# Stick-breaking attention in the mixer: order of the value and triangle events, and order of the matmuls inside the triangle event

A Trainium2 kernel in raw Bass, reviewed for correctness before it was run.

## The reference

~~~python
import jax, jax.numpy as jnp
from jax import lax
import numpy as np
D_MODEL = 1024
BATCH = 1
SEQ = 512
DEPTH = 1
CHUNK = 64
SG_BLOCK = 128
A_WIDTH = 1024
A_GROUPS = 8
A_GROUP_DIM = A_WIDTH // A_GROUPS
B_WIDTH = 1024
B_GROUPS = 8
CONV_WIDTH = 3
D_FF = 4 * D_MODEL
N_BRANCHES = 2
EPS = 1e-6
IN_COLS = 2 * A_WIDTH + 3 * B_WIDTH + N_BRANCHES * D_MODEL
def rmsnorm(x, g):
    xf = x.astype(jnp.float32)
    y = xf * lax.rsqrt(jnp.mean(xf * xf, axis=-1, keepdims=True) + EPS)
    return (y * g.astype(jnp.float32)).astype(x.dtype)
def chunk_mask():
    c = jnp.arange(SG_BLOCK) // CHUNK
    return c[None, :] <= c[:, None]
def spatial_gating(u, v, w_s, b_s):
    bsz, s, _ = v.shape
    vb = v.reshape(bsz, s // SG_BLOCK, SG_BLOCK, A_GROUPS, A_GROUP_DIM)
    w = jnp.where(chunk_mask()[None], w_s, jnp.zeros_like(w_s))
    mixed = jnp.einsum('gij,bnjgc->bnigc', w, vb) + b_s.T[None, None, :, :, None]
    return u * mixed.reshape(bsz, s, A_WIDTH)
def causal_dwconv(z, w):
    s = z.shape[1]
    zp = jnp.pad(z, ((0, 0), (CONV_WIDTH - 1, 0), (0, 0)))
    y = w[0] * zp[:, 0:s]
    for k in range(1, CONV_WIDTH):
        y = y + w[k] * zp[:, k:k + s]
    return y
def first_inputs(seed: int = 0) -> dict:
    key = jax.random.key(seed)
    ks = jax.random.split(key, 16)
    f32 = jnp.float32
    nrm = lambda k, shape, scale: jax.random.normal(k, shape, f32) * scale
    return {
        "x": nrm(ks[0], (BATCH, SEQ, D_MODEL), 1.0),
        "norm_mix_g": 1.0 + nrm(ks[1], (DEPTH, D_MODEL), 0.1),
        "w_in": nrm(ks[2], (DEPTH, D_MODEL, IN_COLS), D_MODEL ** -0.5),
        "b_gate": nrm(ks[3], (DEPTH, N_BRANCHES * D_MODEL), 0.01),
        "norm_v_g": 1.0 + nrm(ks[4], (DEPTH, A_WIDTH), 0.1),
        "w_s": nrm(ks[5], (DEPTH, A_GROUPS, SG_BLOCK, SG_BLOCK), SG_BLOCK ** -0.5),
        "b_s": 1.0 + nrm(ks[6], (DEPTH, A_GROUPS, SG_BLOCK), 0.1),
        "conv_w": nrm(ks[7], (DEPTH, CONV_WIDTH, B_WIDTH), CONV_WIDTH ** -0.5),
        "w_proj_a": nrm(ks[8], (DEPTH, A_WIDTH, D_MODEL), A_WIDTH ** -0.5),
        "w_proj_b": nrm(ks[9], (DEPTH, B_WIDTH, D_MODEL), B_WIDTH ** -0.5),
        "w_out": nrm(ks[10], (DEPTH, D_MODEL, D_MODEL), D_MODEL ** -0.5),
        "norm_ff_g": 1.0 + nrm(ks[11], (DEPTH, D_MODEL), 0.1),
        "w_ff1": nrm(ks[12], (DEPTH, D_MODEL, D_FF), D_MODEL ** -0.5),
        "w_ff2": nrm(ks[13], (DEPTH, D_FF, D_MODEL), D_FF ** -0.5),
        "norm_final_g": 1.0 + nrm(ks[14], (D_MODEL,), 0.1),
    }
def first_block(x, norm_mix_g, w_in, b_gate, norm_v_g, w_s, b_s, conv_w, w_proj_a, w_proj_b,
              w_out, norm_ff_g, w_ff1, w_ff2, norm_final_g):
    split_at = [A_WIDTH, 2 * A_WIDTH, 2 * A_WIDTH + B_WIDTH, 2 * A_WIDTH + 2 * B_WIDTH,
                2 * A_WIDTH + 3 * B_WIDTH, 2 * A_WIDTH + 3 * B_WIDTH + D_MODEL]
    for l in range(DEPTH):
        h = rmsnorm(x, norm_mix_g[l])
        proj = jnp.einsum('bsd,dc->bsc', h, w_in[l])
        u, v, bg, cg, xs, ga, gb = jnp.split(proj, split_at, axis=-1)
        ga = ga + b_gate[l, :D_MODEL]
        gb = gb + b_gate[l, D_MODEL:]
        u = jax.nn.gelu(u, approximate=False)
        v = rmsnorm(jax.nn.gelu(v, approximate=False), norm_v_g[l])
        a = spatial_gating(u, v, w_s[l], b_s[l])
        c = bg * causal_dwconv(cg * xs, conv_w[l])
        m = (jax.nn.sigmoid(ga) * jnp.einsum('bsc,cd->bsd', a, w_proj_a[l])
             + jax.nn.sigmoid(gb) * jnp.einsum('bsc,cd->bsd', c, w_proj_b[l]))
        x = x + jnp.einsum('bsd,de->bse', m, w_out[l])
        hf = rmsnorm(x, norm_ff_g[l])
        z = jax.nn.relu(jnp.einsum('bsd,df->bsf', hf, w_ff1[l]))
        x = x + jnp.einsum('bsf,fd->bsd', z * z, w_ff2[l])
    return rmsnorm(x, norm_final_g)
Q_BLOCK = 128
SB_HEAD_DIM = 64
SB_HEADS = (D_MODEL // 2) // SB_HEAD_DIM
SB_WIDTH = SB_HEADS * SB_HEAD_DIM
GLA_HEADS = 4
GLA_DV = (D_MODEL // 2) // GLA_HEADS
GLA_DK = GLA_DV // 2
GLA_VWIDTH = GLA_HEADS * GLA_DV
GLA_KWIDTH = GLA_HEADS * GLA_DK
GLA_GATE_RANK = 16
GLA_TAU = 16.0
MIX_WIDTH = SB_WIDTH + GLA_VWIDTH
D_FF_2 = 2816
N_MOD = 6
IN_SPLITS = (SB_WIDTH, SB_WIDTH, SB_WIDTH,
             GLA_KWIDTH, GLA_KWIDTH, GLA_VWIDTH,
             GLA_VWIDTH, GLA_GATE_RANK)
IN_WIDTH = sum(IN_SPLITS)
def rms_norm(x, gain):
    xf = x.astype(jnp.float32)
    n = xf * lax.rsqrt(jnp.mean(xf * xf, axis=-1, keepdims=True) + EPS)
    return (n * gain.astype(jnp.float32)).astype(x.dtype)
def modulate(h, shift, scale):
    return h * (1 + scale[:, None, :]) + shift[:, None, :]
def stick_breaking_attention(q, k, v):
    B, S, H, d = q.shape
    q = q.transpose(0, 2, 1, 3)
    k = k.transpose(0, 2, 1, 3)
    v = v.transpose(0, 2, 1, 3)
    scale = d ** -0.5
    outs = []
    for i in range(S // Q_BLOCK):
        start = i * Q_BLOCK
        end = start + Q_BLOCK
        qb = q[:, :, start:end]
        kb = k[:, :, :end]
        vb = v[:, :, :end]
        z = jnp.einsum('bhqd,bhkd->bhqk', qb, kb).astype(jnp.float32) * scale
        t_pos = start + jnp.arange(Q_BLOCK)
        s_pos = jnp.arange(end)
        mask = s_pos[None, :] < t_pos[:, None]
        log_one_minus = jnp.where(mask, jax.nn.log_sigmoid(-z), 0.0)
        shifted = jnp.concatenate(
            [log_one_minus[..., 1:], jnp.zeros_like(log_one_minus[..., :1])], axis=-1)
        between = lax.cumsum(shifted, axis=3, reverse=True)
        weights = jnp.where(mask, jnp.exp(jax.nn.log_sigmoid(z) + between), 0.0)
        outs.append(jnp.einsum('bhqk,bhkd->bhqd', weights.astype(vb.dtype), vb))
    o = jnp.concatenate(outs, axis=2)
    return o.transpose(0, 2, 1, 3).reshape(B, S, H * d)
def gla_chunk_causal(q, k, v, log_alpha):
    B, S, H, dk = q.shape
    dv = v.shape[-1]
    nc = S // CHUNK
    qc = q.reshape(B, nc, CHUNK, H, dk).astype(jnp.float32) * (dk ** -0.5)
    kc = k.reshape(B, nc, CHUNK, H, dk).astype(jnp.float32)
    vc = v.reshape(B, nc, CHUNK, H, dv).astype(jnp.float32)
    la = log_alpha.reshape(B, nc, CHUNK, H, dk).astype(jnp.float32)
    cum = jnp.cumsum(la, axis=2)
    total = cum[:, :, -1]
    k_dec = kc * jnp.exp(total[:, :, None] - cum)
    chunk_kv = jnp.einsum('bnchk,bnchv->nbhkv', k_dec, vc)
    chunk_decay = jnp.exp(total).transpose(1, 0, 2, 3)
    def step(state, inp):
        decay, kv = inp
        state = decay[..., None] * state + kv
        return state, state
    s0 = jnp.zeros((B, H, dk, dv), jnp.float32)
    _, states = lax.scan(step, s0, (chunk_decay, chunk_kv))
    o = jnp.einsum('bnchk,nbhkv->bnchv', qc, states)
    return o.reshape(B, S, H * dv)
def causal_depthwise_conv(u, w, b):
    S = u.shape[1]
    up = jnp.pad(u, ((0, 0), (CONV_WIDTH - 1, 0), (0, 0)))
    out = b
    for j in range(CONV_WIDTH):
        out = out + w[j] * up[:, j:j + S]
    return out
def second_inputs(seed: int = 0) -> dict:
    key = jax.random.key(seed)
    ks = jax.random.split(key, 18)
    def nrm(k, shape, scale):
        return jax.random.normal(k, shape, jnp.float32) * scale
    L, D = DEPTH, D_MODEL
    return {
        "x": nrm(ks[0], (BATCH, SEQ, D), 1.0),
        "c": nrm(ks[1], (BATCH, D), 1.0),
        "w_ada": nrm(ks[2], (L, D, N_MOD * D), 0.5 * D ** -0.5),
        "b_ada": nrm(ks[3], (L, N_MOD * D), 0.01),
        "g_norm1": 1.0 + nrm(ks[4], (L, D), 0.02),
        "w_in": nrm(ks[5], (L, D, IN_WIDTH), D ** -0.5),
        "w_fg2": nrm(ks[6], (L, GLA_GATE_RANK, GLA_KWIDTH), GLA_GATE_RANK ** -0.5),
        "b_fg2": nrm(ks[7], (L, GLA_KWIDTH), 0.1),
        "g_gla_out": 1.0 + nrm(ks[8], (L, GLA_VWIDTH), 0.02),
        "w_out": nrm(ks[9], (L, MIX_WIDTH, D), MIX_WIDTH ** -0.5),
        "g_norm2": 1.0 + nrm(ks[10], (L, D), 0.02),
        "w_up": nrm(ks[11], (L, D, 2 * D_FF_2), D ** -0.5),
        "w_conv": nrm(ks[12], (L, CONV_WIDTH, 2 * D_FF_2), CONV_WIDTH ** -0.5),
        "b_conv": nrm(ks[13], (L, 2 * D_FF_2), 0.01),
        "w_down": nrm(ks[14], (L, D_FF_2, D), D_FF_2 ** -0.5),
        "g_final": 1.0 + nrm(ks[15], (D,), 0.02),
    }
def second_block(x, c, w_ada, b_ada, g_norm1, w_in, w_fg2, b_fg2, g_gla_out, w_out,
              g_norm2, w_up, w_conv, b_conv, w_down, g_final):
    B, S, _ = x.shape
    offsets = np.cumsum(IN_SPLITS)[:-1].tolist()
    for l in range(DEPTH):
        mod = jax.nn.silu(c) @ w_ada[l] + b_ada[l]
        shift1, scale1, gate1, shift2, scale2, gate2 = jnp.split(mod, N_MOD, axis=-1)
        h = modulate(rms_norm(x, g_norm1[l]), shift1, scale1)
        proj = h @ w_in[l]
        sb_q, sb_k, sb_v, gq, gk, gv, gg, gf = jnp.split(proj, offsets, axis=-1)
        o_sb = stick_breaking_attention(
            sb_q.reshape(B, S, SB_HEADS, SB_HEAD_DIM),
            sb_k.reshape(B, S, SB_HEADS, SB_HEAD_DIM),
            sb_v.reshape(B, S, SB_HEADS, SB_HEAD_DIM))
        log_alpha = jax.nn.log_sigmoid(
            (gf @ w_fg2[l] + b_fg2[l]).astype(jnp.float32)) / GLA_TAU
        o_gla = gla_chunk_causal(
            gq.reshape(B, S, GLA_HEADS, GLA_DK),
            gk.reshape(B, S, GLA_HEADS, GLA_DK),
            gv.reshape(B, S, GLA_HEADS, GLA_DV),
            log_alpha.reshape(B, S, GLA_HEADS, GLA_DK))
        oh = o_gla.reshape(B, S, GLA_HEADS, GLA_DV)
        oh = oh * lax.rsqrt(jnp.mean(oh * oh, axis=-1, keepdims=True) + EPS)
        o_gla = (oh.reshape(B, S, GLA_VWIDTH) * g_gla_out[l].astype(jnp.float32)
                 ).astype(x.dtype) * jax.nn.silu(gg)
        mixed = jnp.concatenate([o_sb.astype(x.dtype), o_gla], axis=-1) @ w_out[l]
        x = x + (1 + gate1[:, None, :]) * mixed
        h2 = modulate(rms_norm(x, g_norm2[l]), shift2, scale2)
        u = causal_depthwise_conv(h2 @ w_up[l], w_conv[l], b_conv[l])
        val, gte = jnp.split(u, 2, axis=-1)
        x = x + (1 + gate2[:, None, :]) * ((val * jax.nn.silu(gte)) @ w_down[l])
    return rms_norm(x, g_final)
def setup_inputs(seed=0):
    out = dict(first_inputs(seed))
    for name, value in second_inputs(seed + 1).items():
        if name != "x":
            out[name + "_2"] = value
    return out
def reference(
    x, norm_mix_g, w_in, b_gate, norm_v_g, w_s, b_s, conv_w, w_proj_a, w_proj_b, w_out,
    norm_ff_g, w_ff1, w_ff2, norm_final_g, c_2, w_ada_2, b_ada_2, g_norm1_2, w_in_2, w_fg2_2,
    b_fg2_2, g_gla_out_2, w_out_2, g_norm2_2, w_up_2, w_conv_2, b_conv_2, w_down_2, g_final_2,
):
    x = first_block(
        x, norm_mix_g, w_in, b_gate, norm_v_g, w_s, b_s, conv_w, w_proj_a, w_proj_b, w_out,
        norm_ff_g, w_ff1, w_ff2, norm_final_g,
    )
    return second_block(
        x, c_2, w_ada_2, b_ada_2, g_norm1_2, w_in_2, w_fg2_2, b_fg2_2, g_gla_out_2, w_out_2,
        g_norm2_2, w_up_2, w_conv_2, b_conv_2, w_down_2, g_final_2,
    )
_drawn_inputs = setup_inputs
def setup_inputs(seed=0):
    import zlib
    import numpy as np
    out = dict(_drawn_inputs(seed))
    spreads = {}
    factors = {'b_gate': 8.0,
     'g_norm1_2': 2.686,
     'g_gla_out_2': 6.492,
     'g_norm2_2': 3.897,
     'b_conv_2': 8.0,
     'g_final_2': 2.878}
    for name, (base, spread) in spreads.items():
        noise = np.random.default_rng([zlib.crc32(name.encode()), seed]).standard_normal(out[name].shape)
        drawn = base * np.exp(spread * noise) if base else spread * noise
        out[name] = __import__('jax').numpy.asarray(drawn.astype(out[name].dtype))
    for name, factor in factors.items():
        out[name] = (out[name] * factor).astype(out[name].dtype)
    return out
~~~

## The kernel before

This version passed the check below.

Parts that the change does not touch are left out, as marked.

~~~python
from contextlib import ExitStack
import concourse.bass as bass
from concourse import mybir
P = 128
S = 512
D = 1024
KT = D // P
HALF = KT // 2
HALF_S = S // 2
UNIT = 256
NBLK = S // P
EPS = 1e-6
F2 = 2816
SB_HEADS, SB_DIM = 8, 64
GLA_HEADS, DK, DV, CHUNK = 4, 64, 128, 64
NCH = S // CHUNK
RANK = 16
TAU = 16.0
NMOD = 6
F32 = mybir.dt.float32
F32R = mybir.dt.float32r
BF16 = mybir.dt.bfloat16
ALU = mybir.AluOpType
ACT = mybir.ActivationFunctionType
QUADS = [("v", 2), ("u", 2), ("ga", 2), ("pa", 2), ("cg", 2), ("xs", 2), ("bg", 2), ("gb", 2), ("pb", 2),
         ("out", 2), ("ff", 16), ("w2", 6), ("out2", 2), ("mlp", 12), ("last_up", 3), ("last_down", 1)]
FIRST = {}
for _name, _n in QUADS:
    FIRST[_name] = sum(n for _, n in QUADS[:len(FIRST)])
NQ = sum(n for _, n in QUADS)
OPERANDS = [("x0", 8), ("n1", 8), ("u", 8), ("bg", 8), ("pb", 8), ("n2", 8), ("ff", 32), ("n3", 8), ("gla", 4),
            ("n4", 16), ("mlp", 16), ("last", 6)]
MADE = {}
for _name, _n in OPERANDS:
    MADE[_name] = sum(n for _, n in OPERANDS[:len(MADE)])
VALUES = [(name, n) for name, n in OPERANDS if name not in ("x0", "bg", "n2")]
VALUED = {}
for _name, _n in VALUES:
    VALUED[_name] = sum(n for _, n in VALUES[:len(VALUED)])
C_NMIX, C_BGATE, C_NV, C_CONV, C_NFF, C_C, C_NFIN = 0, 8, 24, 32, 56, 64, 72
C_BADA, C_G1, C_BFG, C_GGLA, C_G2, C_GFIN = 128, 176, 184, 186, 190, 198
C_WCONV, C_BCONV = 256, 388
F2T = 2 * F2 // P
LAST_K = (F2 - 2 * D) // P
DOWN = [(0, 1), (1, 1), (0, 0), (1, 0), (2, 0), (2, 1), (3, 0), (3, 1)]
DOWN_STEP = {part: n for n, part in enumerate(DOWN)}
ADA = 3 * P
ADA_NOW = 10
ADA_LATE = [range(30, 37), range(37, 39), range(39, 48)]
HEADS_AT_ONCE = 2
PARTS = 4
ITEMS = [[(2, 0), (3, 2 * P)], [(1, 0)], [(0, 0)]]
N_ITEMS = len(ITEMS) * SB_HEADS // HEADS_AT_ONCE
TILE_KINDS = [("v", 4), ("q", 2), ("k", 2), ("gk", 2), ("gv", 4), ("q", 2), ("k", 2), ("gq", 2), ("gg", 4)]
MIX_TILES = []
for _name, _n in TILE_KINDS:
    _seen = sum(kind == _name for kind, _ in MIX_TILES)
    MIX_TILES += [(_name, _seen + m) for m in range(_n)]
MIX_TILE = {kind: t for t, kind in enumerate(MIX_TILES)}
Z_BOUND = 40.0
VALUE_WEIGHTS = {4: (0,), 5: (1, 2), 6: (3,), 7: ()}
BEHIND_TILE = {0: (4,), 1: (), 2: (), 3: (5, 6), 4: (7,), 5: (8, 9)}
def mixer_schedule():
    attend = {(8, 0): 0, (9, 1): 1, (10, 2): 2, (11, 3): 3, (13, 1): 4, (14, 3): 5, (17, 0): 6, (17, 3): 7, (18, 3): 8,
              (19, 3): 9, (20, 3): 10, (21, 3): 11, (22, 3): 12, (23, 3): 13}
    others = {(9, 0): [("k_dec", 0)], (9, 3): [("turn_k", 0)], (10, 0): [("k_dec", 1)], (10, 3): [("turn_k", 1)],
              (11, 1): [("turn_gv", 0)], (12, 1): [("turn_gv", 1)], (13, 1): [("turn_gv", 2)], (14, 1): [("turn_gv", 3)],
              (15, 0): [("kv", 0)], (15, 2): [("kv", 1)], (16, 0): [("kv", 2)], (16, 2): [("kv", 3)],
              (23, 1): [("gated", 0), ("gated", 1)]}
    behind = {}
    for n in range(4):
        for part, kind in ((0, "o"), (3, "turn_o")):
            at = (23, 3) if (kind, n) == ("turn_o", 3) else (19 + n, part)
            others[at] = [(kind, n)] + others.get(at, [])
        behind[(19 + n, 0)] = [("ms", n)]
        behind[(19 + n, 1)] = [("unit", n)]
    order = [("tile", 0)]
    for t in range(1, 4):
        order += [("tile", t)]
    order += [("part", (4, 0, 6)), ("part", (4, 6, KT)), ("fg", 0), ("tile", 5), ("fg", 1), ("tile", 6), ("fg", 2), ("decayed", 0),
              ("tile", 7)]
    shaped, split = [], []
    for t in range(8, 24):
        for part in range(PARTS):
            order.append(("part", (t, part * KT // PARTS, (part + 1) * KT // PARTS)))
            order += others.get((t, part), [])
            if split:
                order.append(("lo", split.pop()))
            if shaped:
                split.append(shaped.pop())
                order.append(("sp", split[0]))
            order += behind.get((t, part), [])
            if (t, part) == (22, 1):
                order.append(("silu", 0))
            step = attend.get((t, part))
            if step is not None:
                if step < N_ITEMS:
                    order.append(("z", step))
                    shaped.append(step)
                if step == 0:
                    order.append(("decayed", 1))
                if 1 <= step <= N_ITEMS:
                    order.append(("tri", step - 1))
                if step >= 2:
                    order.append(("pv", step - 2))
    order += [("silu", 1), ("gated", 2), ("gated", 3)]
    return order
MIXER = mixer_schedule()
def vector_order():
    def ends_tile(event):
        return event[0] == "tile" or (event[0] == "part" and event[1][2] == KT)
    order, held, late = [], None, []
    for event in MIXER:
        if event[0] in ("tile", "part"):
            if held is not None:
                order += [held] + late
            held, late = None, []
            if ends_tile(event):
                held = event
        elif held is None or event[0] in ("turn_k", "turn_gv", "turn_o", "z", "lo") or event in (("fg", 1), ("fg", 2)):
            order.append(event)
        else:
            late.append(event)
    return order + ([held] if held is not None else []) + late
VECTOR_MIXER = vector_order()
AUX2 = {e: n for n, e in enumerate(e for e in MIXER if e[0] in ("fg", "turn_k", "turn_gv", "kv", "o", "turn_o"))}
def item(m):
    pair, kind = m // len(ITEMS), m % len(ITEMS)
    blocks = [(i, P * i, S - P * i, c0) for i, c0 in ITEMS[kind]]
    return pair, kind, blocks, sum(width for _, _, width, _ in blocks)
def build(nc, a, out):
    ctx = ExitStack()
    with ctx:
        def sb(name, cols, dt=F32, parts=P):
            return ctx.enter_context(nc.sbuf_tensor(name, [parts, cols], dt))
        def sem(name):
            return ctx.enter_context(nc.semaphore(name))
        scratch = ExitStack()
        under_hi0 = scratch.enter_context(nc.sbuf_tensor("under_hi0", [P, KT * S], F32))
        under_lo0 = scratch.enter_context(nc.sbuf_tensor("under_lo0", [P, KT * S], F32))
        scores_r = scratch.enter_context(nc.sbuf_tensor("scores_low", [P, 6 * S], F32R))
        yb_r = scratch.enter_context(nc.sbuf_tensor("scores_high", [P, 4 * S], F32R))
        kept_r = scratch.enter_context(nc.sbuf_tensor("down_weights_hi", [P, KT * S], F32R))
        mixw = scratch.enter_context(nc.sbuf_tensor("mix_weights", [P, 8 * P], F32))
        scratch.enter_context(nc.sbuf_tensor("under_weights_hi", [P, 4 * KT * P], F32))
        mixb = scratch.enter_context(nc.sbuf_tensor("mix_bias", [P, 8 * P], F32))
        scratch.close()
        hi0 = sb("operand_hi0", KT * S, F32R)
        lo0 = sb("operand_lo0", KT * S, F32R)
        shared = sb("ada_or_attention", 6 * S)
        yb = sb("conv_or_gate", 4 * S)
        kept = sb("kept", KT * S)
        w_hi_five = sb("weights_hi", 5 * KT * P, F32R)
        w_lo_five = sb("weights_lo", 5 * KT * P, F32R)
        w_hi_all, w_lo_all, value_hi, value_lo = (
            w[:, first * KT * P:(first + 4) * KT * P] for first in (1, 0) for w in (w_hi_five, w_lo_five))
        w_hi, w_lo = ([w[:, k * KT * P:(k + 1) * KT * P] for k in range(4)] for w in (w_hi_all, w_lo_all))
        hi1 = sb("operand_hi1", KT * S, F32R)
        lo1 = sb("operand_lo1", KT * S, F32R)
        OP = [(hi0, lo0), (hi1, lo1)]
        raw = [sb(f"raw{j}", KT * UNIT) for j in range(2)]
        x = sb("x_features", KT * S)
        gates = sb("gates", KT * S)
        table = sb("vector_table", 512)
        mod = sb("modulation", NMOD * KT)
# ... lines 166 to 180 left out
        gain2 = sb("gain_of_two_norms", KT)
        neg_one = sb("minus_ones", P, F32R)
        neg_tri = sb("minus_lower_triangle", P, F32R)
        before = sb("key_before_query", P)
        epsc = sb("eps", 1)
        def banks(name, n):
            return ctx.enter_context(nc.psum_tensor(name, [P, n * S], F32))[:, :]
# ... lines 188 to 191 left out
        Z = [two_aux, two_banks]
# ... lines 193 to 200 left out
        E = [shared[:, 2 * j * S:2 * (j + 1) * S] for j in range(3)]
        E_lo = [scores_r[:, 2 * j * S:2 * (j + 1) * S] for j in range(3)]
        E_hi = [yb_r[:, 2 * j * S:2 * (j + 1) * S] for j in range(2)]
        later = [None, ssum[:, :], under_lo0[:, 6 * S:6 * S + 6 * P]]
        GG = [gates[:, n * S:(n + 1) * S] for n in (0, 1, 4, 5)]
        GG_PAIRS = [gates[:, c * S:(c + 2) * S] for c in (0, 4)]
# ... lines 207 to 219 left out
        X_BANKS = [aux[3], ps[3], ps[2], aux[2]]
# ... lines 221 to 225 left out
        gate_dram = nc.dram_tensor("gate_by_feature", (1, D), F32, kind="Internal").ap()
# ... lines 227 to 259 left out
        reset_ready, gate_done = sem("reset_ready"), sem("gate_done")
        z_done, z_low, z_exp, z_log, sp_raw, sp_done, sp_hi, sp_lo, tri_done, w_exp, w_masked, pv_done, later_done = (
            sem(n) for n in ("z_done", "z_low", "z_exp", "z_log", "sp_raw", "sp_done", "sp_hi", "sp_lo", "tri_done", "w_exp",
                             "w_masked", "pv_done", "later_done"))
        attn_hi, attn_lo = sem("attn_hi"), sem("attn_lo")
        rows_landed, gate_written = sem("rows_landed"), sem("gate_written")
# ... lines 266 to 273 left out
        F = FIRST
        MIX_Q = F["w2"]
        mixer_columns = [2 * S, 2 * S + UNIT, 0, S, 3 * S + UNIT, 4 * S, 4 * S + UNIT, UNIT, S + UNIT, 3 * S,
                         5 * S, 5 * S + UNIT]
        def gate_columns(part):
            return hi0[:, 0:KT * 2 * RANK].rearrange("p (k e n) -> p k e n", e=2, n=RANK)[:, :, part, :]
        def heads(buf, c0, width):
            return buf.rearrange("p (e n) -> p e n", e=HEADS_AT_ONCE)[:, :, c0:c0 + width]
        def diagonals(buf, kind):
            if kind == 0:
                return buf.rearrange("p (e b n) -> p e b n", e=HEADS_AT_ONCE, n=2 * P)[:, :, :, 0:P]
            return heads(buf, 0, P)
        def x_free(d):
# ... lines 287 to 290 left out
        NORM = {name: n for n, name in enumerate(["n1", "n2", "n3", "between", "n4", "n4 late"])}
        SUM = {name: n for n, name in enumerate(["n2", "between", "n4"])}
# ... lines 293 to 302 left out
        @block.sync
        def _(sp):
            xt = a["x"][0].rearrange("(b p) n -> p b n", p=P)
            def load_x(c):
                cs = slice(c * 2 * P, (c + 1) * 2 * P)
                sp.dma_start(gates[:, :].rearrange("p (b n) -> p b n", b=NBLK)[:, :, cs], xt[:, :, cs])\
                  .then_inc(x_loaded[c], 16)
            def unit(q, j, w, row_tile, column, k_tiles=KT):
                if not (isinstance(q, int) and q == 0):
                    sp.wait_ge(w_lo_done, 4 * (q - 1) + 2 * j + 2)
                sp.dma_start(raw[j][:, 0:k_tiles * UNIT].rearrange("p (k n) -> p k n", n=UNIT),
                             rows(w)[:, bass.ds(row_tile, k_tiles), bass.ds(column, UNIT)])\
                  .then_inc(raw_landed[j], 16)
            def columns(q0, w, c0, n=2):
                with sp.Fori(0, n) as i:
                    for j in range(2):
                        unit(q0 + i, j, w, 0, c0 + 2 * UNIT * i + UNIT * j)
            w_in = a["w_in"][0]
            for half, landed in enumerate((first_landed, raw_landed[0])):
                load_x(half)
                ks = slice(half * HALF, (half + 1) * HALF)
                sp.dma_start(raw[0][:, :].rearrange("p (k n) -> p k n", n=UNIT)[:, ks, :],
                             rows(w_in)[:, ks, D:D + UNIT]).then_inc(landed, 16)
            for c in range(2, 4):
# ... lines 327 to 338 left out
            columns(F["out"], a["w_out"][0], 0)
            with sp.Fori(0, 4) as c:
                for part in range(2):
                    with sp.Fori(0, 2) as i:
                        q = F["ff"] + 4 * c + 2 * part + i
                        for j in range(2):
# ... lines 345 to 351 left out
            w_up, w_down = a["w_up_2"][0], a["w_down_2"][0]
            with sp.Fori(0, 2) as c:
                with sp.Fori(0, 4) as i:
                    for j in range(2):
                        unit(F["mlp"] + 6 * c + i, j, w_up, 0, D * c + UNIT * i + F2 * j)
                with sp.Fori(0, 2) as i:
                    for j in range(2):
                        unit(F["mlp"] + 6 * c + 4 + i, j, w_down, KT * c, 2 * UNIT * i + UNIT * j)
            sp.dma_start(down_raw.rearrange("p (k n) -> p k n", n=S), rows(w_down)[:, 2 * KT:2 * KT + LAST_K, S:2 * S])\
              .then_inc(down_landed, 16)
            for i in range(3):
# ... lines 363 to 366 left out
            for b in range(NBLK):
                sp.wait_ge(dve_scaled, 2 * b + 2 if b < 3 else 7)
                if b < 3:
                    sp.dma_start(out_rows[b], gates[:, b * D:(b + 1) * D]).then_inc(out_written, 16)
                else:
                    sp.dma_start(out_rows[b][:, S:D], gates[:, b * D + S:(b + 1) * D]).then_inc(out_written, 16)
            sp.wait_ge(out_written, 5 * 16)
        @block.gpsimd
        def _(pool):
            pool.memset(ident[:, :], 0.0).then_inc(masks_begun, 1)
            pool.memset(neg_tri[:, :].bitcast(F32), -1.0).then_inc(masks_begun, 1)
            pool.memset(before[:, :], 1.0).then_inc(masks_begun, 1)
            pool.wait_ge(masks_begun, 3)
            pool.affine_select(out=ident[:, :], in_=ident[:, :], compare_op=ALU.not_equal, fill=1.0, base=0,
                               pattern=[[-1, P]], channel_multiplier=1).then_inc(consts, 1)
            pool.affine_select(out=neg_tri[:, :], in_=neg_tri[:, :].bitcast(F32), compare_op=ALU.is_ge, fill=0.0, base=0,
                               pattern=[[-1, P]], channel_multiplier=1).then_inc(consts, 1)
            pool.affine_select(out=before[:, :], in_=before[:, :], compare_op=ALU.is_gt, fill=0.0, base=0,
# ... lines 385 to 387 left out
            pool.memset(eps_sq, EPS * EPS).then_inc(consts, 1)
            pool.memset(neg_one[:, :].bitcast(F32), -1.0).then_inc(consts, 1)
            pool.memset(epsc[:, :], EPS).then_inc(consts, 1)
            pool.wait_ge(x_loaded[3], 16)
# ... lines 392 to 414 left out
            pool.dma_start(gate_row[:, :], gate_dram[0].partition_broadcast(P)).then_inc(rows_landed, 16)
            def gate_weights(buf, width, c0, signal):
                w = buf[:, 0:LAST_K * width].rearrange("p (k n) -> p k n", n=width)
                pool.tensor_tensor(w, w, gate_row[:, c0:c0 + width].unsqueeze(1).to_broadcast([P, LAST_K, width]),
                                   ALU.mult).then_inc(signal, 1)
            pool.wait_ge(rows_landed, 2 * 16)
# ... lines 421 to 426 left out
        def _(pe):
# ... lines 428 to 437 left out
            def products(q, tiles, op, ready, first, last, k_tiles=KT, bank=None, slot=None):
                a_hi, a_lo = OP[op]
                for kt in range(first, last):
# ... lines 441 to 443 left out
                    for k in tiles:
                        wh, wl = (w[k if slot is None else slot][:, kt * P:(kt + 1) * P] for w in (w_hi, w_lo))
                        dst = ps[k] if bank is None else bank
                        pe.matmul(dst[:, :], wh, ah, start=(kt == 0), stop=False)
                        pe.matmul(dst[:, :], wh, al, start=False, stop=False)
                        mm = pe.matmul(dst[:, :], wl, ah, start=False, stop=(kt == k_tiles - 1))
                        if kt == k_tiles - 1:
                            mm.then_inc(tile_done, 1)
# ... lines 452 to 482 left out
            def sum_squares(norm):
# ... lines 484 to 495 left out
                for b in range(NBLK):
                    pe.matmul(aux[0][:, b:b + 1], sums[:, b * P:(b + 1) * P], mean_w, start=(b == 0), stop=False,
                              skip_group_check=True)
                if norm == "n3":
                    pe.wait_ge(ada_step, 1 + KT * (NMOD * KT // 3))
# ... lines 501 to 504 left out
                for b in range(NBLK):
                    mm = pe.matmul(aux[0][:, b:b + 1], last[:, b * P:(b + 1) * P], mean_w, start=False,
                                   stop=(b == NBLK - 1), skip_group_check=True)
                mm.then_inc(norm_summed, 1)
            def spread_rms(norm, bank=1):
# ... lines 510 to 644 left out
            def low_rank():
                pe.wait_ge(gf_lo, 1)
                for kt in range(KT):
                    c0 = kt * 2 * RANK
                    pe.matmul(aux[2][0:2 * RANK, :], hi0[:, c0:c0 + 2 * RANK], hi1[:, kt * S:(kt + 1) * S],
                              start=(kt == 0), stop=(kt == KT - 1), skip_group_check=True)
                    mm = pe.matmul(aux[2][0:RANK, :], hi0[:, c0:c0 + RANK], lo1[:, kt * S:(kt + 1) * S],
                                   start=False, stop=(kt == KT - 1), skip_group_check=True)
                return mm
            def chunk_products(r):
# ... lines 655 to 663 left out
            def read_states(r):
                pair, first = r // 2, r % 2 * NCH // 2
                for m in range(NCH // 2):
                    c = first + m
                    st = (pair * NCH + c) * DV
                    for e in range(2):
                        part = slice(e * DK, (e + 1) * DK)
                        mm = pe.matmul(aux[2][part, m * DV:(m + 1) * DV], gq[pair][part, c * CHUNK:(c + 1) * CHUNK],
                                       states[part, st:st + DV], start=(m == 0), stop=True, skip_group_check=True)
                return mm
            def mixer_tile(t, first=0, last=KT):
                stream(MIX_Q + t // 4, (t % 4,), 1, first=first, last=last, free=mix_slot(MIX_TILES[t - 2]), bank=ps[t % 2],
                       slot=3 if t == 4 else None)
            def value_blocks(blocks, ready=None):
                for kt in range(KT):
# ... lines 679 to 681 left out
                    for b in blocks:
                        ah, al = (op[:, kt * S + b * P:kt * S + (b + 1) * P] for op in OP[1])
                        dst = ps[b % 2].rearrange("p (t n) -> p t n", n=P)
                        pe.matmul(dst, ah, wh, start=(kt == 0), stop=False)
                        pe.matmul(dst, al, wh, start=False, stop=False)
                        mm = pe.matmul(dst, ah, wl, start=False, stop=(kt == KT - 1))
                        if kt == KT - 1:
                            mm.then_inc(tile_done, 1)
            for event in MIXER:
                kind, n = event
                if kind == "tile":
                    if n == 0:
                        for k in range(4):
                            pe.wait_ge(w_lo_done, 4 * MIX_Q + k + 1)
                            pe.wait_ge(bank_read[k], MIX_Q)
                        value_blocks((0, 1), made(MADE["n3"]))
                    elif 1 < n < 4:
                        pe.wait_ge(*mix_slot(("v", n - 2)))
                        value_blocks((n,))
                    elif n >= 4:
                        mixer_tile(n)
                    if n == 1:
                        sum_squares("between")
                    if n == 2:
                        pe.wait_ge(mod_done, 7)
                        spread_rms("between", 3)
                elif kind == "part":
                    mixer_tile(*n)
                elif kind == "turn_gv":
                    pe.wait_ge(*mix_slot(("gv", n)))
                    fill(event, lambda: turn_into_aux2(tb(n % 2)))
                elif kind == "fg" and n == 0:
                    fill(event, low_rank)
                elif kind == "fg":
                    if n == 1:
                        pe.wait_ge(small_loaded, 64)
                    fill(event, lambda: pe.matmul(aux[2][:, :], wfg[:, (n - 1) * P:n * P], gf_t, start=True, stop=True))
                elif kind == "turn_k":
                    pe.wait_ge(k_dec, n + 1)
                    fill(event, lambda: turn_into_aux2(gate_y[n]))
                elif kind == "kv":
                    fill(event, lambda: chunk_products(n))
                elif kind == "o":
                    pe.wait_ge(g_state, (NCH - 1) * (n // 2 + 1))
                    pe.wait_ge(*mix_slot(("gq", n // 2)))
                    fill(event, lambda: read_states(n))
                elif kind == "turn_o":
                    fill(event, lambda: turn_into_aux2(tb(n % 2)))
                elif kind == "z":
                    pair, which, blocks, width = item(n)
                    if which == 0:
                        pe.wait_ge(*mix_slot(("k", pair)))
                    if n >= 2:
                        pe.wait_ge(w_exp, n - 1)
                    q_t, k_t = tile(gates, pair), tile(gates, 4 + pair)
                    for i, t0, cols, c0 in blocks:
                        for e in range(HEADS_AT_ONCE):
                            part = slice(e * SB_DIM, (e + 1) * SB_DIM)
                            mm = pe.matmul(Z[n % 2][:, e * S + c0:e * S + c0 + cols], k_t[part, t0:t0 + P], q_t[part, t0:S],
                                           start=(c0 == 0), stop=True, skip_group_check=True)
                    mm.then_inc(z_done, 1)
                elif kind == "tri":
                    pair, which, blocks, width = item(n)
                    halves, zb = (E_hi[n % 2], E_lo[n % 3]), Z[n % 2]
                    pe.wait_ge(sp_lo, n + 1)
                    for e in range(HEADS_AT_ONCE):
                        for sp in halves:
                            pe.matmul(zb[:, e * S:e * S + width], neg_tri[:, :], sp[:, e * S:e * S + width],
                                      start=False, stop=True, skip_group_check=True)
                    if which > 0:
                        pe.wait_ge(later_done, 4 * pair + 2 * which)
                    for e in range(HEADS_AT_ONCE):
                        if which == 0:
                            for sp in halves:
                                mm = pe.matmul(zb[:, e * S + P:e * S + 2 * P], neg_one[:, :],
                                               sp[:, e * S + 2 * P:e * S + 3 * P], start=False, stop=True,
                                               skip_group_check=True)
                        else:
                            cols = (which + 1) * P
                            mm = pe.matmul(zb[:, e * S + P:e * S + P + cols], neg_one[:, :].bitcast(F32),
                                           later[which][:, e * cols:(e + 1) * cols], start=False, stop=True,
                                           skip_group_check=True)
                    mm.then_inc(tri_done, 1)
                elif kind == "pv":
                    pair, which, blocks, width = item(n)
                    pe.wait_ge(w_masked, n + 1)
                    if n == 0:
                        pe.wait_ge(*mix_slot(("v", 3)))
                        pe.wait_ge(x_kept, 5 + KT)
                    if which == 0 and pair > 0:
                        pe.wait_ge(attn_lo, pair)
                    for i, t0, cols, c0 in blocks:
                        for e in range(HEADS_AT_ONCE):
                            h = HEADS_AT_ONCE * pair + e
                            mm = pe.matmul(aux[3][e * SB_DIM:(e + 1) * SB_DIM, t0:S],
                                           v_tok[:, i * S + h * SB_DIM:i * S + (h + 1) * SB_DIM],
                                           E[n % 3][:, e * S + c0:e * S + c0 + cols], start=(which == 0 and c0 == 0),
                                           stop=True, skip_group_check=True)
                    mm.then_inc(pv_done, 1)
            def mixer_made(kt):
                if kt < 4:
                    pe.wait_ge(attn_lo, kt + 1)
                else:
                    pe.wait_ge(operand, MADE["gla"] + kt - 3)
            for k in range(4):
                pe.wait_ge(bank_read[k], F["out2"])
            stream_quad(F["out2"], 0, mixer_made)
            def half_products(tiles, op, h, signal, ready=None, first=0, last=KT):
                a_hi, a_lo = OP[op]
                for kt in range(first, last):
                    if ready is not None:
                        ready(kt)
                    columns = slice(kt * S + h * HALF_S, kt * S + (h + 1) * HALF_S)
                    for k in tiles:
                        wh, wl = w_hi[k][:, kt * P:(kt + 1) * P], w_lo[k][:, kt * P:(kt + 1) * P]
                        dst = ps[k][:, tokens(h)]
                        pe.matmul(dst, wh, a_hi[:, columns], start=(kt == 0 and h == 0), stop=False, skip_group_check=True)
                        pe.matmul(dst, wh, a_lo[:, columns], start=False, stop=False, skip_group_check=True)
                        mm = pe.matmul(dst, wl, a_hi[:, columns], start=False, stop=(kt == KT - 1), skip_group_check=True)
                        if kt == KT - 1 and signal is not None:
                            mm.then_inc(signal, 1)
            def sum_half(h):
                pe.wait_ge(half_sum, 3 * (h + 1))
                pe.wait_ge(half_sq, 4 * (h + 1))
                for j, sums in enumerate((ssum[:, :], tb(1))):
                    for b in (2 * h, 2 * h + 1):
                        mm = pe.matmul(aux[0][:, b:b + 1], sums[:, b * P:(b + 1) * P], mean_w,
                                       start=(j == 0 and b == 2 * h), stop=(j == 1), skip_group_check=True)
                mm.then_inc(norm_summed, 1)
            def spread_half(h, bank):
                pe.wait_ge(inv_done, NORM["n4"] + h + 1)
                for b in (2 * h, 2 * h + 1):
                    mm = pe.matmul(aux[bank][:, b * P:(b + 1) * P],
                                   rms[:, NBLK + b:NBLK + b + 1].to_broadcast([P, P]), ident[:, :], start=True, stop=True)
                mm.then_inc(norm_spread, 1)
            def n4_made(h):
                return lambda kt: pe.wait_ge(operand, MADE["n4"] + KT * h + kt + 1)
            q = F["out2"] + 1
            for k in range(4):
                pe.wait_ge(w_lo_done, 4 * q + k + 1)
                pe.wait_ge(bank_read[k], q)
                half_products((k,), 0, 0, half_done)
# ... lines 824 to 855 left out
            def turn_block(b):
# ... lines 857 to 859 left out
                for n in range(KT):
                    pe.matmul(down_banks[b][n // 4][:, n % 4 * P:(n % 4 + 1) * P], tile(x, n)[:, b * P:(b + 1) * P],
                              ident[:, :], start=(n % 4 == 0), stop=True, is_transpose=True, skip_group_check=True)
            def down_products(parts, ready=None):
                a_hi, a_lo = OP[0]
                for kt in range(LAST_K):
                    if ready is not None:
                        ready(kt)
                    for b, half in parts:
# ... lines 869 to 876 left out
                        for lhs, rhs in ((ah, wh), (al, wh), (ah, wl)):
                            mm = pe.matmul(dst, lhs, rhs, start=False, stop=(kt == LAST_K - 1), skip_group_check=True)
                        if kt == LAST_K - 1:
                            mm.then_inc(down_done, 1)
# ... lines 881 to 892 left out
        def _(act):
# ... lines 894 to 1112 left out
            def low_rank_weights():
                act.activation(gate_columns(0), raw_gf[:, :].rearrange("p (k n) -> p k n", n=RANK),
                               ACT.Copy).then_inc(gf_hi, 1)
            norm("n3", 1, 0, low_rank_weights, preload=False)
            for event in MIXER:
                kind, n = event
# ... lines 1119 to 1179 left out
                elif kind == "z":
# ... lines 1181 to 1184 left out
                    act.activation(e, e, ACT.Ln, bias=one).then_inc(z_log, 1)
                elif kind == "sp":
                    width = item(n)[3]
                    act.wait_ge(sp_done, n + 1)
                    if n >= 2:
                        act.wait_ge(tri_done, n - 1)
                    act.activation(heads(E_hi[n % 2], 0, width), heads(E[n % 3], 0, width), ACT.Copy).then_inc(sp_hi, 1)
                elif kind == "tri":
                    pair, which, blocks, width = item(n)
                    act.wait_ge(tri_done, n + 1)
                    if which < 2:
                        act.wait_ge(later_done, 4 * pair + 2 * which + 2)
                    act.activation(heads(E[n % 3], 0, width), heads(Z[n % 2], 0, width), ACT.Exp).then_inc(w_exp, 1)
                elif kind == "pv" and n % len(ITEMS) == 2:
                    pair = n // len(ITEMS)
                    act.wait_ge(pv_done, n + 1)
# ... lines 1201 to 1292 left out
        def _(dve):
# ... lines 1294 to 1447 left out
            dve.wait_ge(table_kept, 3)
            def ada(piece, kts, sums=acc[:, :], late=False):
                if kts[0] == 0:
                    dve.wait_ge(ada_landed, 16 * (piece + 1))
# ... lines 1452 to 1461 left out
            ADA_PART = {1: range(0, 4), 2: range(4, KT)}
# ... lines 1463 to 1528 left out
            def first_layer(c, i):
                for k in range(4):
# ... lines 1531 to 1538 left out
                    if n == KT - 1:
                        rest(0, n, tA[n % 2][:, :], MADE["ff"] + KT * c + n, settle=False)
            def second_layer(c, i):
                for k in range(4):
# ... lines 1543 to 1609 left out
            for event in VECTOR_MIXER:
# ... lines 1611 to 1685 left out
                elif kind == "z":
                    width = item(n)[3]
                    dve.wait_ge(z_done, n + 1)
                    if n >= 3:
                        dve.wait_ge(pv_done, n - 2)
                    dve.tensor_scalar(heads(E[n % 3], 0, width), heads(Z[n % 2], 0, width), Z_BOUND, None,
                                      ALU.min).then_inc(z_low, 1)
                elif kind == "sp":
                    pair, which, blocks, width = item(n)
                    e = heads(E[n % 3], 0, width)
                    dve.wait_ge(z_log, n + 1)
                    dve.tensor_tensor(e, heads(Z[n % 2], 0, width), e, ALU.max).then_inc(sp_raw, 1)
                    dve.wait_ge(sp_raw, n + 1)
                    d = diagonals(E[n % 3], which)
                    mask = before[:, :].unsqueeze(1)
                    if which == 0:
                        mask = mask.unsqueeze(1)
                    dve.tensor_tensor(d, d, mask.to_broadcast(list(d.shape)), ALU.mult).then_inc(sp_done, 1)
                    dve.wait_ge(sp_done, n + 1)
                    if which == 0:
                        if pair > 0:
                            dve.wait_ge(tri_done, n - 1)
                        dve.tensor_copy(heads(later[1], 0, P), heads(E[n % 3], 0, P)).then_inc(later_done, 1)
                        dve.tensor_tensor(heads(later[1], P, P), heads(E[n % 3], P, P), heads(E[n % 3], 2 * P, P),
                                          ALU.add).then_inc(later_done, 1)
                    elif which == 1:
                        dve.wait_ge(later_done, 4 * pair + 2)
                        if pair > 0:
                            dve.wait_ge(tri_done, n - 1)
                        dve.tensor_copy(heads(later[2], 0, P), heads(E[n % 3], 0, P)).then_inc(later_done, 1)
                        dve.tensor_tensor(heads(later[2], P, 2 * P), heads(E[n % 3], P, 2 * P), heads(later[1], 0, 2 * P),
                                          ALU.add).then_inc(later_done, 1)
                elif kind == "lo":
                    pair, which, blocks, width = item(n)
                    dve.wait_ge(sp_hi, n + 1)
                    if which < 2:
                        dve.wait_ge(later_done, 4 * pair + 2 * which + 2)
                    dve.tensor_tensor(heads(E_lo[n % 3], 0, width), heads(E[n % 3], 0, width),
                                      heads(E_hi[n % 2].bitcast(F32), 0, width), ALU.subtract).then_inc(sp_lo, 1)
                elif kind == "pv" and n % len(ITEMS) == 2:
                    pair = n // len(ITEMS)
                    dve.wait_ge(attn_hi, pair + 1)
# ... lines 1728 to 1847 left out
INPUTS = ["x", "norm_mix_g", "w_in", "b_gate", "norm_v_g", "w_s", "b_s", "conv_w", "w_proj_a", "w_proj_b", "w_out",
          "norm_ff_g", "w_ff1", "w_ff2", "norm_final_g", "c_2", "w_ada_2", "b_ada_2", "g_norm1_2", "w_in_2", "w_fg2_2", "b_fg2_2",
          "g_gla_out_2", "w_out_2", "g_norm2_2", "w_up_2", "w_conv_2", "b_conv_2", "w_down_2", "g_final_2"]
def kernel(**inputs):
    import numpy as np
    from concourse import bacc
    from concourse.bass_utils import run_bass_kernel_spmd
    nc = bacc.Bacc("TRN2", target_bir_lowering=False, num_devices=1)
    arrays, aps = {}, {}
    for name in INPUTS:
        array = np.ascontiguousarray(inputs[name])
        arrays[f"in_{name}"] = array
        aps[name] = nc.dram_tensor(f"in_{name}", array.shape, mybir.dt.from_np(array.dtype), kind="ExternalInput").ap()
    out = nc.dram_tensor("out", (1, S, D), F32, kind="ExternalOutput").ap()
# ... lines 1862 to 1865 left out
~~~

## The change

The change aims to keep the PE busy while an attention item's softplus is still being split into high and low parts. In each attention step the value product of item `step - 2`, whose weights should already be masked, now goes ahead of the triangle sums of item `step - 1`. Within the triangle event, the product with the carried sums `later[which]` is issued as soon as those sums exist and the raw scores have been read. The products that need the split halves come last, and the final one signals `tri_done`.

~~~diff
--- before.py
+++ after.py
@@ -98,12 +98,12 @@
                     order.append(("z", step))
                     shaped.append(step)
                 if step == 0:
                     order.append(("decayed", 1))
+                if step >= 2:
+                    order.append(("pv", step - 2))
                 if 1 <= step <= N_ITEMS:
                     order.append(("tri", step - 1))
-                if step >= 2:
-                    order.append(("pv", step - 2))
     order += [("silu", 1), ("gated", 2), ("gated", 3)]
     return order
 MIXER = mixer_schedule()
 def vector_order():
@@ -742,26 +742,26 @@
                     mm.then_inc(z_done, 1)
                 elif kind == "tri":
                     pair, which, blocks, width = item(n)
                     halves, zb = (E_hi[n % 2], E_lo[n % 3]), Z[n % 2]
+                    if which > 0:
+                        cols = (which + 1) * P
+                        pe.wait_ge(later_done, 4 * pair + 2 * which)
+                        pe.wait_ge(sp_raw, n + 1)
+                        for e in range(HEADS_AT_ONCE):
+                            pe.matmul(zb[:, e * S + P:e * S + P + cols], neg_one[:, :].bitcast(F32),
+                                      later[which][:, e * cols:(e + 1) * cols], start=False, stop=True,
+                                      skip_group_check=True)
                     pe.wait_ge(sp_lo, n + 1)
-                    for e in range(HEADS_AT_ONCE):
-                        for sp in halves:
-                            pe.matmul(zb[:, e * S:e * S + width], neg_tri[:, :], sp[:, e * S:e * S + width],
-                                      start=False, stop=True, skip_group_check=True)
-                    if which > 0:
-                        pe.wait_ge(later_done, 4 * pair + 2 * which)
                     for e in range(HEADS_AT_ONCE):
                         if which == 0:
                             for sp in halves:
-                                mm = pe.matmul(zb[:, e * S + P:e * S + 2 * P], neg_one[:, :],
-                                               sp[:, e * S + 2 * P:e * S + 3 * P], start=False, stop=True,
-                                               skip_group_check=True)
-                        else:
-                            cols = (which + 1) * P
-                            mm = pe.matmul(zb[:, e * S + P:e * S + P + cols], neg_one[:, :].bitcast(F32),
-                                           later[which][:, e * cols:(e + 1) * cols], start=False, stop=True,
-                                           skip_group_check=True)
+                                pe.matmul(zb[:, e * S + P:e * S + 2 * P], neg_one[:, :],
+                                          sp[:, e * S + 2 * P:e * S + 3 * P], start=False, stop=True,
+                                          skip_group_check=True)
+                        for sp in halves:
+                            mm = pe.matmul(zb[:, e * S:e * S + width], neg_tri[:, :], sp[:, e * S:e * S + width],
+                                           start=False, stop=True, skip_group_check=True)
                     mm.then_inc(tri_done, 1)
                 elif kind == "pv":
                     pair, which, blocks, width = item(n)
                     pe.wait_ge(w_masked, n + 1)
~~~

## The check

The check is the build for the chip, then a run in the instruction-level simulator with its race detector on. The run must end, and the outputs must be finite and agree with the reference within bounds. The ways it can end:

A. it passes
B. a data race: two accesses to the same memory (SBUF, PSUM or DRAM) that nothing orders, a PSUM bank conflict among them
C. a semaphore race: a wait that different increments can meet, or an increment or clear that is not ordered with a wait and can change what the wait sees
D. deadlock or hang: instructions wait on each other for ever, whether the build finds the cycle, the simulator stops, or the run times out
E. NaN or inf turns up in an output or on the way
F. wrong values: finite, but they differ from the reference by more than the check allows
G. a read of memory that was never written or still holds another tile's data, or an access out of bounds
H. the build refuses the kernel: no space, an operand or instruction that the hardware rules do not allow, or a check of the builder such as low-precision accumulation
I. the chip stops the program with an error

## The review, before the run

**Overwriting scores in PSUM (the riskiest place).** The `later` product used to follow `pe.wait_ge(sp_lo, n + 1)`. It now adds into `Z[n % 2]` earlier, while the softplus may still be in progress.
- The visible readers of the raw scores are DVE's `ALU.min` under "z" and DVE's `ALU.max` under "sp". ACT's visible `Ln` works in place on `e`.
- The `max` carries `then_inc(sp_raw, 1)`, once per item. The new `pe.wait_ge(sp_raw, n + 1)` therefore waits for exactly that read.
- The `min` comes earlier on DVE, and the `max` waits on `z_log`, which follows the `min`'s result through ACT.
- Later work of "sp" and "lo" touches only E, E_lo, E_hi, `later` and the mask `before`. No read of the bank is left unordered.

**Carried sums.** Each pair gives four `later_done` increments: two at kind 0 for `later[1]`, two at kind 1 for `later[2]`.
- The PE waits for `4 * pair + 2 * which`. For pair 1 this is 6 at kind 1 and 8 at kind 2, both exact.
- For reuse at n = 3p, DVE waits `tri_done >= 3p - 1`, so item 3p-2, the last PE reader of `later[1]`, is done.
- At n = 3p+1 it waits for 3p, which covers item 3p-1 and `later[2]`.
- `tri_done` sits on the last matmul of the event, after the `later` reads in PE order.

**Accumulation.** The score matmuls start each bank with `c0 == 0` and set bits over the whole width. The added ranges are [P, 2P) for kind 0, [P, 3P) for kind 1 and [P, 4P) for kind 2, all inside widths 384, 384 and 512. Every added product has `start=False`, so order changes only fp32 rounding. `mm` is bound on all paths, and `cols` is set before its use.

**Swap of pv and tri: lost implications.** `pv_done` for item s-2 no longer implies tri(s-1), so each user was checked.
- DVE "z" n waits `pv_done >= n - 2`, so pv(n-3) is done. It rewrites E[n%3], which shares memory with E_lo[n%3]. Their PE readers were tri(n-3) and pv(n-3), and tri(n-3) still precedes pv(n-3).
- E_hi reuse has its own `act.wait_ge(tri_done, n - 1)`.
- Z reuse has `pe.wait_ge(w_exp, n - 1)`.
- `later[2]` lies in operand lo0 tiles 6 and 7. From the GLA operand order those appear to belong to gated 2 and 3, which come after pv(11), itself after tri(11).

**Deadlock.** Step s on PE is now z(s), pv(s-2), tri(s-1).
- pv(s-2) needs `w_masked >= s-1`, which rests on tri(s-2) from step s-1 and its Exp. Neither needs tri(s-1).
- The added `attn_lo` wait ahead of tri matters at pv(3p). DVE forms that value at event pv(3p-1), step 3p+1, one step earlier.
- `vector_order` can delay such an event only to the next part. Example: pv(5) at (17,3) is flushed at (18,0), before step 8 at (18,3) needs `attn_lo >= 2`.
- ACT at kind 2 now waits `pv_done` before tri(s-1), in the same order as PE.
- sp(n) waits for tri(n-2), issued in step n-1. "lo" for s-1 is always scheduled before step s, including the tight pair (17,0), (17,3).
- The new `sp_raw` and `later_done` waits were already prerequisites of `sp_lo`, so no new cause is introduced.

**aux[3].** pv of a new pair waits `attn_lo >= pair` before starting over the bank, as before.

**Counts derived from the schedule.** `AUX2` does not number tri or pv, so its values stay the same. `MIX_TILES` does not depend on the order of events.

**Numerics.** The sums are the same finite terms, with no overflow path through the partial sum. Dtypes and shapes of every matmul are unchanged.

**Least trusted.** The early write into `zb` deserves the least trust, because ACT's full "z" branch and the code that raises `w_masked` are not shown. The names and visible waits indicate that ACT reads E and that masking follows `w_exp`.

Chances: A 0.92, B 0.025, C 0.005, D 0.025, E 0.005, F 0.01, G 0.005, H 0.004, I 0.001.

Forecast: A.

## The result

The version passed the check. It also gave the right result on a Trainium2 chip.

## An earlier try

An earlier version of this change failed with a data race:

~~~text
PsumBankConflict: PSUM bank conflict (core 0): PE WRITE(bank23) and the earlier DVE READ(bank23) both use PSUM bank 2, partitions 0-31, and nothing orders them: the earlier instruction is DVE instruction #636 and engine PE is only synchronized with DVE instructions through #635. Two engines may not access one 2048-byte PSUM bank within the same 32-partition quadrant at the same time, reads included and whether or not their bytes overlap (here partitions 0-127 on DVE and 0-127 on PE): the bank is one single-ported RAM per partition and the hardware does not arbitrate. On trn2 the NEFF runs to completion and NRT reports TRAINIUM_NC_ERROR_TYPE_PSUM_COLLISION (NRT_EXEC_COMPLETED_WITH_ERR, code 1004), a colliding read can return corrupted data and a colliding Activation or DVE write is mostly dropped; measured for every pairing of a PE write, an Activation read or write and a DVE read or write in one block, clean across quadrants and across banks. Order the two with a semaphore wait, or put them on different banks. (neuron-cc's scheduler fences such pairs, in a pass concourse does not run; Tile serializes the accesses to each PSUM bank.)
[cut]
~~~

From that version to this one:

~~~diff
--- before.py
+++ after.py
@@ -740,18 +740,19 @@
                             mm = pe.matmul(Z[n % 2][:, e * S + c0:e * S + c0 + cols], k_t[part, t0:t0 + P], q_t[part, t0:S],
                                            start=(c0 == 0), stop=True, skip_group_check=True)
                     mm.then_inc(z_done, 1)
                 elif kind == "tri":
                     pair, which, blocks, width = item(n)
                     halves, zb = (E_hi[n % 2], E_lo[n % 3]), Z[n % 2]
                     if which > 0:
                         cols = (which + 1) * P
                         pe.wait_ge(later_done, 4 * pair + 2 * which)
+                        pe.wait_ge(sp_raw, n + 1)
                         for e in range(HEADS_AT_ONCE):
                             pe.matmul(zb[:, e * S + P:e * S + P + cols], neg_one[:, :].bitcast(F32),
                                       later[which][:, e * cols:(e + 1) * cols], start=False, stop=True,
                                       skip_group_check=True)
                     pe.wait_ge(sp_lo, n + 1)
                     for e in range(HEADS_AT_ONCE):
                         if which == 0:
                             for sp in halves:
                                 pe.matmul(zb[:, e * S + P:e * S + 2 * P], neg_one[:, :],
~~~

## Which parts matter

Each of these was run through the same check:

- the change without its part at lines 102 to 105 (from `if 1 <= step <= N_ITEMS:`) of the kernel before: passed the check
- the change without its part at lines 746 to 752 (from `pe.wait_ge(sp_lo, n + 1)`) of the kernel before: gave wrong values ("output 0 (1, 512, 1024): relative error 2.496e-01 (under 2e-2 is asked for); farthest at (0, 460, 840): -4.382920742034912 for 0.24910233914852142")

## Why

**The early write into the scores' bank.** Under "tri", the product with `later[which]` now adds into `zb = Z[n % 2]` before `pe.wait_ge(sp_lo, n + 1)`. That bank still holds the raw scores, which DVE reads twice per item. The "z" event takes `ALU.min` of them, and the "sp" event takes `ALU.max` of the scores and the logarithm. The `max` carries `.then_inc(sp_raw, 1)`, once per item, so `pe.wait_ge(sp_raw, n + 1)` waits for item n's own read. DVE waits for `z_log` before the `max`, and the visible ACT code raises that from an in-place `Ln` on `e`, which appears to be E holding the `min`'s result; the ACT lines before it are left out.

The other wait does not cover that read. `later_done` rises by two in "sp" of kind 0 and by two in "sp" of kind 1. At kind 1 the PE waits for `4 * pair + 2`, which "sp" of the pair's kind 0 item reaches. At kind 2 it waits for `4 * pair + 4`, which "sp" of kind 1 reaches. In both cases the last increment comes from item n - 1, so it says nothing of item n's `max`.

**What the earlier try shows.** It lacked only `pe.wait_ge(sp_raw, n + 1)` and failed with `PsumBankConflict`. A PE write and a DVE read used one bank, and PE was "only synchronized with DVE instructions through #635" when the read was #636. The added line removed the failure. The message does not name the DVE operation, and the bank layout is left out above. The added wait orders the PE after item n's `max` and the DVE reads before it, so the fix places #636 among the reads up to that `max` without saying which one it is. Without the wait, a late `max` could also have read scores with the carried sums already added; that effect on the values was not run.

**Accumulation.** The score matmuls of item n come first in PE order and set the written bits over the whole width, starting with `start=(c0 == 0)`. Their widths are 384, 384 and 512 for kinds 0, 1 and 2. The `later` product covers columns 128 to 383 at kind 1 and 128 to 511 at kind 2, so it always adds to written columns. All products of "tri" use `start=False`, so their order changes only fp32 rounding.

**Both halves of the rewrite belong together.** With the part at lines 746 to 752 put back as before, the run gave a relative error of 2.496e-01. Read against the diff, that mixture issues the `neg_tri` products twice, because the new second loop also holds them. It also loses the `later` product, because the old `else` branch is gone. This run shows that each term must enter exactly once; it does not test the early placement by itself.

**Moving pv ahead of tri.** Step s on the PE is now z(s), pv(s-2), tri(s-1). pv(s-2) waits for `w_masked`, which, as its name and the visible `Exp` suggest, rests on tri(s-2), issued one step earlier. DVE's "z" rewrites `E[n % 3]` after `pv_done >= n - 2`. That covers pv(n-3), and tri(n-3) still precedes it. E_hi, `later` and Z have their own waits on `tri_done` or `w_exp`. The version without the swap also passed, so the swap is not needed for right values, and the early product does not depend on it.

**Not settled.** No run removed the `later_done` wait, and no timing is shown, so nothing says how much either half gains. The code that raises `w_masked` is left out above.

## On a chip

The version also gave the right result on a Trainium2 chip, so for these inputs the values are settled there. A simulator pass would not by itself show the speed on a chip, and nothing shown gives a time. For the earlier try, the tool message and the Trainium skill's page on PSUM say that such a collision ends the run with status 1004 and can give wrong data; no chip run of that try is shown.

## The review in hindsight

The review was right. The deciding step was to ask who still reads the scores when the early product lands. It answered with a line: "The new `pe.wait_ge(sp_raw, n + 1)` therefore waits for exactly that read." The earlier try failed without that one wait, so the place the review put first and trusted least was where the danger lay.

It also counted `later_done` against its waits, 6 at kind 1 and 8 at kind 2 for pair 1. It did not go on to say that both values are reached by item n - 1, which is why the `sp_raw` wait cannot be dropped as a duplicate. Its remark that both new waits "were already prerequisites of `sp_lo`" is sound as an argument against deadlock.

Its treatment of the swap held: the version with the swap passed, and the version with the old order of the two events passed as well. It was open about resting on parts of ACT's "z" branch and of the masking code that are left out above.

## What to carry to other kernels

When an accumulating matmul is moved ahead of a wait, list every engine that still reads or writes its PSUM bank, and for each find a semaphore raised by its last such access for the same item, or a chain of waits that orders that access. A wait for the matmul's own operand may be met by the previous item and then says nothing of this item's reads of the bank. The Trainium skill's page on PSUM counts reads in a collision and asks for order by bank and quadrant. When terms of one sum are moved between loops, check that each enters exactly once, since the half-applied form here gave wrong values.
